# A change to a kernel

A Trainium2 kernel in raw Bass. Each change is traced through the code before it is run; then its result is given, and at the end why.

## The inputs

From the reference program:

~~~python
D_MODEL = 1024
BATCH = 1
SEQ = 2048
DEPTH = 1
DEC_BATCH = 8
DEC_SEQ = 1
PAST_LEN = 2048
PAGE_SIZE = 128
HEAD_DIM_A = 64
N_HEADS_A = D_MODEL // 128
N_KV_A = N_HEADS_A // 4
GROUP_A = N_HEADS_A // N_KV_A
WIDTH_A = N_HEADS_A * HEAD_DIM_A
WINDOW = 128
BLOCK_Q = 128
ROT_DIM = HEAD_DIM_A // 4
ROPE_THETA = 500000.0
HEAD_DIM_B = 128
N_HEADS_B = D_MODEL // 256
WIDTH_B = N_HEADS_B * HEAD_DIM_B
CHUNK_B = 64
EPS = 1e-6
PROJ_SIZES = [WIDTH_A, N_KV_A * HEAD_DIM_A, N_KV_A * HEAD_DIM_A, WIDTH_A,
              WIDTH_B, WIDTH_B, WIDTH_B, WIDTH_B]
D_IN = sum(PROJ_SIZES)
SPLIT_POINTS = [int(s) for s in np.cumsum(PROJ_SIZES)[:-1]]
kernel_name = 'hybrid_swa_sink_hgrn2_gated_merge_adaln_step'
_drawn_inputs = setup_inputs
def setup_inputs(seed: int = 0) -> dict:
    key = jax.random.key(seed)
    ks = jax.random.split(key, 24)
    f32 = jnp.float32
    nrm = lambda k, shape, s: jax.random.normal(k, shape, f32) * s
    D = D_MODEL
    return {
        'x_prompt': nrm(ks[0], (BATCH, SEQ, D), 1.0),
        'x_sample': nrm(ks[1], (DEC_BATCH, DEC_SEQ, D), 1.0),
        'cache_win_k': nrm(ks[2], (DEPTH, DEC_BATCH, WINDOW, N_KV_A, HEAD_DIM_A), 1.0),
        'cache_win_v': nrm(ks[3], (DEPTH, DEC_BATCH, WINDOW, N_KV_A, HEAD_DIM_A), 1.0),
        'state_hgrn': nrm(ks[4], (DEPTH, DEC_BATCH, N_HEADS_B, HEAD_DIM_B, HEAD_DIM_B), 0.3),
        'c_prompt': nrm(ks[5], (BATCH, D), 1.0),
        'c_sample': nrm(ks[6], (DEC_BATCH, D), 1.0),
        'w_ada': nrm(ks[7], (DEPTH, D, 3 * D), 0.5 * D ** -0.5),
        'b_ada': nrm(ks[8], (DEPTH, 3 * D), 0.02),
        'norm_g': 1.0 + nrm(ks[9], (DEPTH, D), 0.05),
        'w_in': nrm(ks[10], (DEPTH, D, D_IN), D ** -0.5),
        'q_norm_g': 1.0 + nrm(ks[11], (DEPTH, HEAD_DIM_A), 0.05),
        'k_norm_g': 1.0 + nrm(ks[12], (DEPTH, HEAD_DIM_A), 0.05),
        'sinks': nrm(ks[13], (DEPTH, N_HEADS_A), 0.5),
        'lb_logits': nrm(ks[14], (DEPTH + 1, WIDTH_B), 0.5),
        'o_norm_g': 1.0 + nrm(ks[15], (DEPTH, HEAD_DIM_B), 0.05),
        'w_merge': nrm(ks[16], (DEPTH, D, 2 * D), D ** -0.5),
        'b_merge': nrm(ks[17], (DEPTH, 2 * D), 0.1),
        'w_proj_a': nrm(ks[18], (DEPTH, WIDTH_A, D), WIDTH_A ** -0.5),
        'w_proj_b': nrm(ks[19], (DEPTH, WIDTH_B, D), WIDTH_B ** -0.5),
        'w_out': nrm(ks[20], (DEPTH, D, D), D ** -0.5),
    }
def setup_inputs(seed=0):
    import zlib
    import numpy as np
    out = dict(_drawn_inputs(seed))
    spreads = {}
    factors = {'q_norm_g': 27.185, 'sinks': 200.0, 'o_norm_g': 5.297, 'b_merge': 6.126}
    for name, (base, spread) in spreads.items():
        noise = np.random.default_rng([zlib.crc32(name.encode()), seed]).standard_normal(out[name].shape)
        drawn = base * np.exp(spread * noise) if base else spread * noise
        out[name] = __import__('jax').numpy.asarray(drawn.astype(out[name].dtype))
    for name, factor in factors.items():
        out[name] = (out[name] * factor).astype(out[name].dtype)
    return out
~~~

## The kernel

This version passes the check below. Parts that the changes do not touch are left out, as marked.

~~~python
import numpy as np
import concourse.bass as bass
from concourse import mybir
from contextlib import ExitStack
F32, F32R, I32, U8 = mybir.dt.float32, mybir.dt.float32r, mybir.dt.int32, mybir.dt.uint8
ALU, ACT, AX = mybir.AluOpType, mybir.ActivationFunctionType, mybir.AxisListType
D, SEQ, NS = 1024, 2048, 8
TB, NIT = 512, 4
P, KT, NT = 128, D // 128, TB // 128
HB = 4
DH, G, M4 = 64, 2, 4
EPS = 1e-6
NEG = -1e30
C_QA, C_KA, C_VA, C_ZA, C_QB, C_FB, C_IB, C_ZB = 0, 512, 640, 768, 1280, 1792, 2304, 2816
V_ADA, V_NG, V_BM, V_LB0, V_LB1, V_OG, NV = 0, 24, 32, 48, 52, 56, 57
def _merges():
    out = [(c, j) for j in range(4) for c in ("ga", "gb")]
    for j in range(8):
        out += [("pa", j), ("pb", j)] + ([("ga", j + 2), ("gb", j + 2)] if 1 < j < 6 else [])
    return out
UNITS = ([("B", t) for t in range(NT)] + [("A", t) for t in range(NT)] + [("za", m) for m in range(4)]
         + [("f", h) for h in range(4)] + [("qb", h) for h in range(4)] + [("ib", t) for t in range(NT)] + [("zb", h) for h in range(4)]
         + _merges()
         + [(o, t) for o in ("o0", "o1", "o2") for t in range(NT)])
NU = len(UNITS)
UIX = {u: n for n, u in enumerate(UNITS)}
OUT_COLS = {"o0": (0, 3), "o1": (3, 3), "o2": (6, 2)}
BLOCKS = ([("q", 3), ("k", 0), ("v", 0)] + [("q", m) for m in range(3)] + [("za", m) for m in range(4)]
# ... lines 29 to 31 left out
NB = len(BLOCKS)
BIX = {u: n for n, u in enumerate(BLOCKS)}
NSLOT, NRAW = 6, 3
SLOT = [n % NSLOT for n in range(22)] + [4, 5, 0, 1]
SLOT[18:22] = [0, 1, 2, 3]
SLOT += [(3 + n) % NSLOT for n in range(24)] + [3, 4, 5, 0, 1, 2, 3, 4]
def unit_blocks(u):
    kind, j = UNITS[u]
    if kind == "A":
        return [BIX[("q", m)] for m in range(3)]
    if kind == "B":
        return [BIX[("q", 3)], BIX[("k", 0)], BIX[("v", 0)]]
    if kind == "ib":
        return [BIX[("ib", h)] for h in range(4)]
    if kind in OUT_COLS:
        c, n = OUT_COLS[kind]
        return [BIX[("out", c + i)] for i in range(n)]
    return [BIX[("pa" if kind == "pb" else kind, j)]]
FIRST_UNIT, FINAL_UNIT = {}, {}
# ... lines 51 to 54 left out
GROUPS = {0: [["q3", "k0", "v0"], ["q0", "q1", "q2"], ["za0", "za1", "za2", "za3"], ["f0", "f1", "f2", "f3"],
# ... lines 56 to 60 left out
GROUPS = {it: [[BIX[(n[:-1], int(n[-1]))] for n in g] for g in gs] for it, gs in GROUPS.items()}
EARLY = {BIX[n]: v for n, v in {("q", 3): .5, ("k", 0): .5, ("v", 0): 1, ("q", 0): 2, ("q", 1): 2.5,
                                ("q", 2): 3}.items()}
OUT_AT = (60, 60.5, 61, 62, 62.5, 63.5, 65, 66)
SPOT, HOLDER, ATTACH, BURST_AT = [], [], {}, {}
COST = {"A": 3, "B": 3, "pa": 2, "pb": 2, "o0": 3, "o1": 3, "o2": 2}
BEGIN = [0]
# ... lines 68 to 95 left out
SIDE, USES, BANK, PARTS = {}, {b: [] for b in ("XA", "XB", "XC", "XD")}, {}, {}
def put(it, u, hf, task, a, bank=None, key=None):
    SIDE.setdefault((it, u, hf), []).append((task, a, bank, key or (it, task, a)))
for _t in range(NT):
    BANK[(-1, "xT", _t)] = "XB" if _t % 2 else "XA"
    USES[BANK[(-1, "xT", _t)]].append((-1, "xT", _t))
SAMPLE_SLOT = {}
S_AT = (18, 20, 23, 26, 28, 31, 33, 36, 38)
def at_half(it, n, *rest):
    put(it, n // 2, n % 2, *rest)
put(0, 0, 0, "xturn", 3)
for it in range(NIT):
    if it == 0:
        put(0, 3, 0, "gm", 0, "XA")
# ... lines 110 to 173 left out
for it in range(NIT):
    for u in range(NU):
        for hf in (0, 1):
# ... lines 177 to 182 left out
USE = {key: n for b in USES for n, key in enumerate(USES[b])}
TH = {(c, j): j for c in ("za", "f", "zb") for j in range(4)}
# ... lines 185 to 192 left out
SEMS = (["D0_full", "D1_full", "D0_free", "D1_free"] + [f"X{c}_{w}" for c in "ABCD" for w in ("full", "free")]
        + [f"w_in{n}" for n in range(NRAW)] + ["w_hi", "w_lo", "burst", "th_full", "kk", "sq", "ssq", "qa", "k_sc",
           "lvl", "at0", "smax", "p_exp", "p_norm", "kst", "on", "yf", "yh", "yl", "x_in0", "x_in1", "xst", "rstd",
           "xn", "h_hi", "h_lo", "grow", "s_rows", "s_th", "s_sq8", "s_sc", "s_exp", "s_p", "ckv",
           "s_f", "esel", "s_sq", "s_yb", "s_y", "s_o", "s_win", "s_st_out", "xsr"]
        + [f"xr{t}" for t in range(NT)] + [f"out{t}" for t in range(NT)] + [f"s_st{b}" for b in range(NS)]
        + [f"ada{k}" for k in range(KT)] + [f"gw{p}" for p in range(4)]
        + ["p_late", "p_load0", "p_load1", "p_load2", "p_load3", "p_load4", "p_c", "p_T", "p_xs", "p_mod", "p_vec", "p_lb", "p_exp0", "p_rows", "p_scale", "p_x2",
           "p_x3", "p_bg", "fin", "act_step", "dve_step", "pool_step"])
class Eng:
    def __init__(self, eng, own, sems):
        self.e, self.own, self.sems = eng, own, sems
        self.n, self.seen, self.at = {}, {}, None
    def wait_ge(self, name, n):
        if n > self.seen.get(name, 0):
            self.e.wait_ge(self.sems[name], n)
            self.seen[name] = n
    def done(self, ins, name=None, at=None, by=1):
        name = name or self.own
        self.n[name] = self.n.get(name, 0) + by
        ins.then_inc(self.sems[name], by)
        self.at = (name, at or self.n[name])
    def settle(self):
        self.wait_ge(*self.at)
    def unit_full(self, it, u):
        self.wait_ge(f"D{u % 2}_full", (it * NU + u) // 2 + 1)
    def unit_left(self, it, kind, j):
        u = UIX[(kind, j)]
        self.wait_ge(f"D{u % 2}_free", (it * NU + u) // 2 + 1)
    def leave(self, ins, it, u):
        self.done(ins, f"D{u % 2}_free", (it * NU + u) // 2 + 1)
    def full(self, *key):
        self.wait_ge(f"{BANK[key]}_full", USE[key] + 1)
    def freed(self, *key):
        self.wait_ge(f"{BANK[key]}_free", USE[key] + 1)
    def free(self, ins, *key):
        self.done(ins, f"{BANK[key]}_free", USE[key] + 1)
def build(nc, A, O):
    ctx = ExitStack()
    with ctx:
        def sb(name, shape, dt=F32):
            return ctx.enter_context(nc.sbuf_tensor(name, shape, dt))
        ident, ones = sb("ident", [P, P]), sb("ones", [P, P])
# ... lines 236 to 239 left out
        sel, gm = misc[:, 0:9], misc[:, 9:11]
        gain4 = sb("gain4", [P, 4, DH])
        vec = sb("vec", [P, NV])
        sink_b, sink_s = sb("sink_b", [P, 8]), sb("sink_s", [8, 1])
        shift, gscale = sb("shift", [P, KT, 9]), sb("gscale", [P, KT, 9])
# ... lines 245 to 254 left out
        h_hi, h_lo = sb("h_hi_t", [P, KT, TB], F32R), sb("h_lo_t", [P, KT, TB], F32R)
# ... lines 256 to 259 left out
        AT = R1[:, :].rearrange("p (h n) -> p h n", h=HB)
        grow = R1[:, 0:D]
        R2 = sb("p_or_hf", [P, 1024])
        p_t = R2[:, :].rearrange("p (m n) -> p m n", m=M4)
        R3 = sb("PT_or_qa", [P, 1024])
        PT = R3[:, :].rearrange("p (a n) -> p a n", a=2)
        hf = [r[:, :].rearrange("p (k n) -> p k n", k=KT) for r in (R2, R3)]
# ... lines 267 to 272 left out
        hS, yS = sb("hS_or_yS", [P, KT, 32]), sb("cT_or_ab", [P, KT, 32])
# ... lines 274 to 281 left out
        vrow, selbc = kst[0:NV, 0], kst[:, 1]
        first = ExitStack()
        s_st = first.enter_context(nc.sbuf_tensor("s_st", [P, NS, HB * P], F32))
# ... lines 285 to 287 left out
        sza = first.enter_context(nc.sbuf_tensor("silu_za", [P, 4, TB], F32))
        ibtok = first.enter_context(nc.sbuf_tensor("ibtok", [P, NT, HB * P], F32))
        first.close()
        first = ExitStack()
        xr = first.enter_context(nc.sbuf_tensor("xr", [P, NT, D], F32))
# ... lines 293 to 295 left out
        qq = first.enter_context(nc.sbuf_tensor("qq", [P, HB, TB], F32))
        ff = first.enter_context(nc.sbuf_tensor("ff", [P, HB, TB], F32))
        kk = first.enter_context(nc.sbuf_tensor("kk", [P, HB, TB], F32))
        qT = first.enter_context(nc.sbuf_tensor("qT_or_szb", [P, M4, TB], F32))
# ... lines 300 to 302 left out
        def thx(kind, j):
            n = TH[(kind, j)]
            return th[:, n, :] if n < 4 else (R2, R3)[n // 2 - 2][:, TB * (n % 2):TB * (n % 2) + TB]
        def f32(ap):
            return ap.bitcast(F32)
        sm = sb("sm", [P, 688])
        def small(n, start=[0]):
            a = sm[:, start[0]:start[0] + n]
            start[0] += n
            return a
# ... lines 313 to 321 left out
        def part(n, start=[0]):
            a = sS[:, start[0]:start[0] + n]
            start[0] += n
            return a
# ... lines 326 to 333 left out
        pb = {}
        for b, w in (("D0", 512), ("D1", 512), ("XA", 1024), ("XB", 1024), ("XC", 512), ("XD", 512)):
            pb[b] = ctx.enter_context(nc.psum_tensor(f"ps_{b}", [P, w], F32))
        XA, XB, XC, XD = (pb[b] for b in ("XA", "XB", "XC", "XD"))
        S = {n: ctx.enter_context(nc.semaphore("s_" + n)) for n in SEMS}
        def flat(t, n):
            return t.rearrange("p h n -> p (h n)")[:, 0:n]
        ada = [flat(t, 2 * D) for t in (qq[:, :, :], ff[:, :, :], kk[:, :, :], qT[:, :, :], sza[:, :, :],
                                        ibtok[:, :, :], s_st[:, 0:4], th[:, :, :])]
        gate_w = [ada[k].rearrange("p (k n) -> p k n", k=2) for k in (1, 2, 4, 5)]
        x_p = [x_t[:, 0], x_t[:, 1]] + [s_st[:, 4 + 2 * n:6 + 2 * n].rearrange("p a n -> p (a n)") for n in (0, 1)]
        mod_rows = ada[0]
        cT = yS
        xs_row = R3[0:8, :]
# ... lines 348 to 375 left out
        for it in (0, 1):
# ... lines 377 to 382 left out
        def _(sp):
            s = Eng(sp, "none", S)
            def load(dst, src, name, **kw):
                s.done(sp.dma_start(dst, src, **kw), name, by=16)
            load(ident[:, :], A["c_ident"], "p_load0")
            load(misc[:, :], A["c_misc"], "p_load0")
            load(R2[0:8, :], A["c_sample"], "p_load0")
            load(R2[8:9, :], A["c_prompt"], "p_load0")
            def ada_load(k):
                load(ada[k], A["w_ada"][0, P * k:P * k + P, 0:2 * D], f"ada{k}")
            ada_load(0), ada_load(1)
            load(x_p[0], x[0:P, :], "x_in0")
            load(x_p[1], x[P:2 * P, :], "x_in1")
            load(xs_row, xs, "p_load1")
            for r0, r1, n in ((V_ADA, V_NG, "b_ada"), (V_NG, V_BM, "norm_g"), (V_BM, V_LB0, "b_merge"),
                              (V_LB0, V_OG, "lb_logits")):
                load(vrow[r0:r1], A[n].rearrange("a (r c) -> (a r) c", c=P), "p_load1")
            load(vrow[V_OG:NV], A["o_norm_g"], "p_load1")
            ada_load(2), ada_load(3)
            load(x_p[2], x[2 * P:3 * P, :], "p_x2")
            load(x_p[3], x[3 * P:4 * P, :], "p_x3")
            for k in range(4, KT):
                ada_load(k)
            def weights(n):
                if n >= NRAW:
                    s.wait_ge("w_lo", n - NRAW + 1)
                    if n - NRAW in bursts:
                        s.wait_ge(*bursts[n - NRAW])
                for dst, src in block_dmas(n):
                    load(dst, src, f"w_in{n % NRAW}")
            def x_tile(it, t):
                load(x_t[:, t % 2], x[(it + 1) * TB + P * t:(it + 1) * TB + P * t + P, :], f"x_in{t % 2}")
# ... lines 415 to 486 left out
                    load(O[1][:, 0, :], rowsS[:, 0:D], "fin")
            for n in range(NRAW):
                weights(n)
            load(ones[:, :], A["c_ones"], "p_load2")
            load(eye32[:, :], A["c_eye32"], "p_load2")
            load(lm_in, A["c_lmask"], "p_load2")
            load(rope[:, :, :], A["c_rope"].rearrange("p (t n) -> p t n", n=24), "p_load3")
            for n in range(4):
                load(gain4[:, n, :], A["q_norm_g" if n < 2 else "k_norm_g"].broadcast_to([P, DH]), "p_load3")
            for p in range(4):
                s.wait_ge("p_mod", (1, 2, 3, 3)[p])
                load(gate_w[p], A["w_ada"][0, 2 * P * p:2 * P * p + 2 * P, 2 * D:3 * D].rearrange(
                    "(k p) n -> p k n", p=P), f"gw{p}")
            load(amask[:, :], A["c_amask"], "p_load4")
            load(sink_b[:, :], A["sinks"].broadcast_to([P, 8]), "p_load4")
            load(sink_s[:, :], A["sinks"].rearrange("a h -> h a"), "p_load4", allow_slow_non_contiguous=True)
# ... lines 503 to 521 left out
        def _(pe):
            mm, tr = nc.tensor.matmul, nc.tensor.transpose
            s = Eng(pe, "none", S)
            s.wait_ge("p_load0", 64)
            for k in range(KT):
                ins = tr(XA[:, 9 * k:9 * k + 9], R2[0:9, P * k:P * k + P], ident[0:9, 0:9])
            s.done(ins, "p_T")
            s.wait_ge("p_c", 1)
            for p in range(4):
                for k in (2 * p, 2 * p + 1):
                    s.wait_ge(f"ada{k}", 16)
                for n, b in enumerate(("D0", "D1", "XC", "XD")):
                    for k in (2 * p, 2 * p + 1):
                        r = slice(32 * (k % 4), 32 * (k % 4) + 32)
                        ins = mm(pb[b][r, :], cT[:, k, :], ada[k][:, 512 * n:512 * n + 512], start=k < 4, stop=k >= 4)
                s.done(ins, "p_mod")
                if p == 0:
                    s.wait_ge("p_load1", 16 * 6)
                    s.done(tr(XB[:, 512:512 + NV], vrow, ident[0:NV, 0:NV]), "p_T")
            s.wait_ge("p_vec", 1)
            def x_turn(it, t, src):
                key = (it, "xT", t)
                bank = pb[BANK[key]]
                s.wait_ge(f"{BANK[key]}_free", USE[key])
                s.wait_ge("xn", 4 * (it + 1) + t + 1)
                for k in range(KT):
                    ins = tr(bank[:, P * k:P * k + P], src[:, P * k:P * k + P], ident[:, :])
                s.done(ins, f"{BANK[key]}_full")
            x_turn(-1, 0, x_p[0]), x_turn(-1, 1, x_p[1])
            s.wait_ge("p_rows", 4)
            s.wait_ge("p_xs", 1)
            for k in range(KT):
                tr(pb["D1"][:, NS * k:NS * k + NS], xs_row[:, P * k:P * k + P], ident[0:NS, 0:NS])
            for n in range(2 * KT):
                ins = mm(pb["D0"][:, 9 * n:9 * n + 9], mod_rows[:, P * n:P * n + P], sel, start=True, stop=True)
            s.done(ins, "p_T")
            x_turn(-1, 2, x_p[2])
            def dense(it, u, hf_):
                kind, j = UNITS[u]
                blocks = unit_blocks(u)
                bank = pb[f"D{u % 2}"]
                s0, nb = SLOT[blocks[0]], len(blocks)
                if hf_ == 0:
                    s.wait_ge(f"D{u % 2}_free", (it * NU + u) // 2)
                    s.wait_ge("w_lo", it * NB + blocks[-1] + 1)
                    if u < NT:
                        s.wait_ge("h_lo", 4 * it + u + 1)
                    if u == 1:
                        s.wait_ge("p_scale", 1)
                    if (kind, j) == ("pa", 0):
                        s.wait_ge("yl", 16 * it + 4)
                    if (kind, j) == ("pb", 0):
                        s.wait_ge("yl", 16 * it + 8)
                hi, lo, k0, nk = h_hi, h_lo, 0, KT
                if kind == "pa":
                    hi, lo, nk = ya_hi, ya_lo, 4
                elif kind == "pb":
                    hi, lo, k0, nk = yb_hi, yb_lo, 4, 4
                elif kind in OUT_COLS:
                    hi, lo = y_hi, y_lo
                for k in range(hf_ * nk // 2, (hf_ + 1) * nk // 2):
                    if u == 60:
                        s.wait_ge("yl", 16 * it + 9 + k)
                    for r, (w, a) in enumerate(((w_hi, hi), (w_hi, lo), (w_lo, hi))):
                        go, end = (k == 0 and r == 0), (k == nk - 1 and r == 2)
                        if kind in ("A", "B", "ib", *OUT_COLS):
                            ins = mm(bank[:, 0:P * nb].rearrange("p (n c) -> p n c", c=P), a[:, k, P * j:P * j + P],
                                     w[:, s0:s0 + nb, k, :], start=go, stop=end)
                        else:
                            ins = mm(bank[:, :], w[:, s0, k0 + k, :], a[:, k, :], start=go, stop=end)
                if hf_:
                    s.done(ins, f"D{u % 2}_full")
            def side(it, task, a, key):
# ... lines 595 to 606 left out
                if task == "gm":
                    for p in range(4):
                        s.wait_ge(f"gw{p}", 16)
                        for n in range(2):
                            for k in (2 * p, 2 * p + 1):
# ... lines 612 to 614 left out
                elif task == "gb":
                    s.wait_ge("grow", 1)
                    s.wait_ge("p_late", 1)
                    for n in range(2):
                        ins = mm(bank[:, 512 * n:512 * n + 512], selbc, grow[:, 512 * n:512 * n + 512],
# ... lines 620 to 624 left out
                elif task == "bu":
                    n = it * NB + a
                    s.wait_ge("p_scale", 1)
                    s.wait_ge(f"w_in{n % NRAW}", came[n])
                    c = [b_ for _, b_ in PARTS[key]].index(a)
# ... lines 630 to 782 left out
        def _(act):
            fn = nc.scalar.activation
            s = Eng(act, "act_step", S)
            def split_hi(n):
                s.wait_ge(f"w_in{n % NRAW}", came[n])
                if HOLDER[n] >= 0:
                    s.unit_full(*divmod(HOLDER[n], NU))
                s.done(fn(w_hi[:, SLOT[n % NB]], w_raw[:, n % NRAW], ACT.Copy), "w_hi")
            def squares(src, t, junk):
                for c in range(2):
                    s.wait_ge("xst", s.n.get("xst", 0))
                    s.done(fn(junk, src[:, 512 * c:512 * c + 512], ACT.Square,
                              accum_out=xst[:, 2 * t + c:2 * t + c + 1]), "xst")
            def scale_x(it, t, src):
                s.wait_ge("rstd", it + 2)
                s.done(fn(src, src, ACT.Copy, scale=rst[:, t:t + 1]), "xn")
            def h_high(it, t):
                if it >= 0 and t == 0:
                    s.unit_full(it, UIX[("gb", 7)])
                s.freed(it, "xT", t)
                s.done(fn(h_hi[:, :, P * t:P * t + P], hf[t % 2], ACT.Copy), "h_hi")
            s.wait_ge("x_in0", 16)
            squares(x_p[0], 0, srow[:, :])
            s.wait_ge("x_in1", 16)
            squares(x_p[1], 1, srow[:, :])
            s.wait_ge("p_x2", 16)
            squares(x_p[2], 2, srow[:, :])
            s.wait_ge("p_x3", 16)
            squares(x_p[3], 3, srow[:, :])
            s.wait_ge("p_lb", 1)
            s.done(fn(lbt[:, 1:3, :], lbt[:, 1:3, :], ACT.Exp), "p_exp0")
            for t in range(NT):
                scale_x(-1, t, x_p[t])
            s.wait_ge("p_mod", 4)
            s.done(fn(mod_rows[:, 512:1024], pb["D1"][:, :], ACT.Copy), "p_rows")
            s.done(fn(mod_rows[:, 1536:2048], XD[:, :], ACT.Copy), "p_rows")
            for n in ATTACH[-1]:
                split_hi(n)
            h_high(-1, 0)
            h_high(-1, 1)
            h_high(-1, 2)
            h_high(-1, 3)
            def evac(it, u):
                kind, j = UNITS[u]
                bank = pb[f"D{u % 2}"]
                if kind in ("pa", "pb", *OUT_COLS):
                    return
                s.unit_full(it, u)
                if (kind, j) in TH:
                    dst = thx(kind, j)
                    if (it, kind, j) in TH_PREV:
                        it0, k0, j0 = TH_PREV[(it, kind, j)]
                        if k0 == "f":
                            s.wait_ge("kk", 4 * it0 + j0 + 1)
                        else:
                            s.unit_left(it0, {"ga": "pa", "gb": "pb"}.get(k0, k0), j0)
                    if kind == "za":
                        s.wait_ge("ssq", 8 * it + 8)
                    if (kind, j) == ("ga", 0):
                        s.freed(it, "PV", 7)
                if kind == "f":
                    s.leave(fn(dst, bank[:, :], ACT.Tanh, scale=0.5), it, u)
                elif kind in ("ga", "gb"):
                    c = 8 * (kind == "gb") + j
                    s.leave(fn(dst, bank[:, :], ACT.Tanh, scale=0.5, bias=bm_half[:, c:c + 1]), it, u)
                elif kind in ("za", "zb"):
                    s.done(fn(dst, bank[:, :], ACT.Tanh, scale=0.5), "th_full")
                elif kind == "qb":
                    s.leave(fn(qq[:, j, :], bank[:, :], ACT.Copy), it, u)
                elif kind == "ib":
                    for t in range(NT):
                        s.wait_ge(f"out{t}", 16 * it)
                    s.leave(fn(ibtok[:, j, :], bank[:, :], ACT.Copy), it, u)
                elif kind in ("A", "B"):
                    n = 8 * it + j + 4 * (kind == "A")
                    if it and n % 8 == 0:
                        s.unit_left(it - 1, "pb", 7)
                    s.wait_ge("ssq", n - 1)
                    w = 384 if kind == "A" else 256
                    ins = fn(sqt[:, j % 2, 0:w], bank[:, 0:w], ACT.Square)
                    if kind == "B":
                        ins = fn(vtok[:, 1 + j, :], bank[:, 256:384], ACT.Copy)
                    s.done(ins, "sq")
            def high(dst, n):
                s.done(fn(dst, yf[:, n % 2, :] if dst.shape[-1] == TB else
                          yf[:, n % 2, :].rearrange("p (m n) -> p m n", m=4), ACT.Copy), "yh", n + 1)
# ... lines 869 to 974 left out
        def _(dve):
# ... lines 976 to 978 left out
            def do(ins, name=None):
                s.done(ins, name)
                s.settle()
            def leave(ins, it, u):
                s.leave(ins, it, u)
                s.settle()
            def free(ins, *key):
                s.free(ins, *key)
                s.settle()
            def bear():
                v.memset(idle[:, :], 0.0)
            def rsqrt(out, a, t, u):
                do(ts(t.bitcast(I32), a.bitcast(I32), 1, None, ALU.logical_shift_right))
                do(ts(out.bitcast(I32), t.bitcast(I32), -1.0, float(0x5F3759DF), ALU.mult, ALU.add))
                for _ in range(3):
                    do(tt(t, out, out, ALU.mult))
                    do(tt(u, t, a, ALU.mult))
                    do(ts(t, u, -0.5, 1.5, ALU.mult, ALU.add))
                    do(tt(out, out, t, ALU.mult))
            def rotate(q, row, n):
                x16 = q[:, :, 0:16].rearrange("p n (c d) -> p n c d", c=2)
                np_ = q.shape[0]
                r1, r2 = rt1[0:np_, 0:n], rt2[0:np_, 0:n]
                row = row[0:np_]
                s.done(tt(r1, x16, row[:, 0:8].unsqueeze(1).unsqueeze(1).broadcast_to([np_, n, 2, 8]), ALU.mult))
                for c in range(2):
                    s.done(tt(r2[:, :, c, :], x16[:, :, 1 - c, :],
                              row[:, 8 + 8 * c:16 + 8 * c].unsqueeze(1).broadcast_to([np_, n, 8]), ALU.mult))
                s.settle()
                return tt(x16, r1, r2, ALU.add)
            def wide(c0, n):
                return vec[:, c0:c0 + KT].unsqueeze(2).broadcast_to([P, KT, n])
            def row_scales(it):
                s.wait_ge("xst", 8 * (it + 2))
                do(tt(xw3, xst[:, 0:8:2], xst[:, 1:8:2], ALU.add))
                do(ts(xw3, xw3, 1.0 / D, EPS, ALU.mult, ALU.add))
                rsqrt(rst, xw3, xw1, xw2)
                do(ts(rst, rst, 1.0, None, ALU.mult), "rstd")
            def modulate(it, t):
                s.full(it, "xT", t)
                s.wait_ge("h_lo", 4 * (it + 1) + t - 1)
                bank = pb[BANK[(it, "xT", t)]]
                for k in range(KT):
                    ins = ts(hf[t % 2][:, k, :], bank[:, P * k:P * k + P], gscale[:, k, 8:9], shift[:, k, 8:9],
                             ALU.mult, ALU.add)
                free(ins, it, "xT", t)
            s.done(v.memset(hS[:, :, :], 0.0))
            do(v.memset(cT[:, :, :], 0.0))
            s.wait_ge("p_T", 1)
            s.done(cp(cT[:, :, 0:9], XA[:, 0:72].rearrange("p (k b) -> p k b", k=KT)), "p_c")
            s.wait_ge("p_load1", 16 * 6)
            n8 = slice(0, NS)
            for c in range(2):
                s.done(v.bn_stats(bst[n8, c, :], xs_row[:, 512 * c:512 * c + 512]))
            s.settle()
            bear()
# ... lines 1035 to 1037 left out
            rsqrt(rs8[n8], u8[n8], t8[n8], mv[n8, 0:1])
            do(ts(xs_row, xs_row, rs8[n8], None, ALU.mult), "p_xs")
            s.wait_ge("p_T", 2)
            do(cp(vec[:, :], XB[:, 512:512 + NV]), "p_vec")
            lb0, lb1 = vec[:, V_LB0:V_LB1], vec[:, V_LB1:V_OG]
            do(tt(lbt[:, 0, :], lb0, lb1, ALU.max))
            s.done(tt(lbt[:, 1, :], lb0, lbt[:, 0, :], ALU.subtract))
            do(tt(lbt[:, 2, :], lb1, lbt[:, 0, :], ALU.subtract), "p_lb")
            row_scales(-1)
            s.done(v.memset(state[:, :, :], 0.0))
            s.done(v.memset(kT[:, 0:P], 0.0))
            s.done(v.memset(vtok[:, 0, :], 0.0))
            s.done(ts(bm_half[:, :], vec[:, V_BM:V_LB0], 0.5, None, ALU.mult))
            s.done(ts(og_half[:, :], vec[:, V_OG:NV], 0.5, None, ALU.mult))
            s.wait_ge("p_exp0", 1)
            do(tt(lbt[:, 3, :], lbt[:, 1, :], lbt[:, 2, :], ALU.add))
            do(v.reciprocal(lbt[:, 3, :], lbt[:, 3, :]))
# ... lines 1055 to 1059 left out
            do(tt(fb[:, :], lbt[:, 4, :], fs[:, :], ALU.add))
            s.wait_ge("p_mod", 4)
            s.done(cp(mod_rows[:, 0:512], pb["D0"][:, :]), "p_rows")
            s.done(cp(mod_rows[:, 1024:1536], XC[:, :]), "p_rows")
            s.wait_ge("p_T", 3)
            mods = [pb["D0"][:, 72 * c:72 * c + 72].rearrange("p (k b) -> p k b", k=KT) for c in (0, 1)]
            s.done(tt(shift[:, :, :], mods[0], wide(V_ADA, 9), ALU.add))
            do(tt(gscale[:, :, :], mods[1], wide(V_ADA + KT, 9), ALU.add))
            do(stt(gscale[:, :, :], gscale[:, :, :], 1.0, wide(V_NG, 9), ALU.add, ALU.mult))
            modulate(-1, 0)
            modulate(-1, 1)
            do(tt(hS[:, :, 0:NS], pb["D1"][:, 0:NS * KT].rearrange("p (k b) -> p k b", k=KT), gscale[:, :, 0:NS],
                  ALU.mult))
            do(tt(hS[:, :, 0:NS], hS[:, :, 0:NS], shift[:, :, 0:NS], ALU.add), "p_scale")
            modulate(-1, 2)
            modulate(-1, 3)
            s.wait_ge("p_load2", 48)
            s.done(cp(lmask[:, :, :].rearrange("p l n -> p (l n)"), lm_in))
            s.wait_ge("p_load3", 16 * 5)
            def evac(it, u):
                kind, j = UNITS[u]
# ... lines 1081 to 1139 left out
            def blocks(a, w):
                r = a[:, :, 0:TB].rearrange("p h (n c r) -> p h n c r", c=2, r=w)
                return r[:, :, :, 0, :], r[:, :, :, 1, :]
            def yf_slot(n):
                s.wait_ge("yl", n - 1)
                return yf[:, n % 2, :].rearrange("p (m n) -> p m n", m=4)
            def side(it, task, a, key):
# ... lines 1147 to 1206 left out
                elif task == "S":
                    t, mp = divmod(a, 2)
                    c = P if (it, t) == (0, 0) else 0
                    if a == 0:
                        s.wait_ge("h_lo", 4 * it + 4)
                        s.wait_ge("p_load4", 48)
                    if a >= 1:
                        s.full(it, "PT", a - 1)
# ... lines 1215 to 1366 left out
            for it in range(NIT):
                for u in range(NU):
                    if (it, u) == (1, 0):
                        s.wait_ge("h_lo", 8)
                        do(cp(esel, ident[0:8, 0:8].unsqueeze(2).broadcast_to([8, 8, P])), "esel")
                    for hf_ in (0, 1):
                        tasks = SIDE.get((it, u, hf_), [])
                        early = [x_ for x_ in tasks if hf_ and x_[0] in ("PV", "norm")]
                        for task, a, _, key in early:
# ... lines 1376 to 1382 left out
        def _(pool):
            g_ = nc.gpsimd
            s = Eng(pool, "pool_step", S)
            def split_lo(n):
                s.wait_ge("w_hi", n + 1)
                c = SLOT[n % NB]
                for k in range(0, KT, 2):
                    ins = g_.tensor_tensor(w_lo[:, c, k:k + 2], w_raw[:, n % NRAW, k:k + 2], f32(w_hi[:, c, k:k + 2]),
                                           ALU.subtract)
                s.done(ins, "w_lo")
            def h_low(it, t):
                s.wait_ge("h_hi", 4 * (it + 1) + t + 1)
                c = slice(P * t, P * t + P)
                for k in range(0, KT, 2):
                    ins = g_.tensor_tensor(h_lo[:, k:k + 2, c], hf[t % 2][:, k:k + 2], f32(h_hi[:, k:k + 2, c]), ALU.subtract)
                s.done(ins, "h_lo")
            def low(dst, hi, n):
                s.wait_ge("yh", n + 1)
                src = yf[:, n % 2, :]
                if dst.shape[-1] != TB:
                    src = src.rearrange("p (m n) -> p m n", m=4)
                s.done(g_.tensor_tensor(dst, src, f32(hi), ALU.subtract), "yl", n + 1)
            for n in ATTACH[-1]:
                split_lo(n)
            for t in range(NT):
                h_low(-1, t)
            for it in range(NIT):
                for u in range(NU):
                    for hf_ in (0, 1):
# ... lines 1412 to 1466 left out
OUTS = [(1, SEQ, D), (NS, 1, D), (1, 1, P, G, DH), (1, 1, P, G, DH), (1, 1, HB, P, P),
        (1, NS, P, G, DH), (1, NS, P, G, DH), (1, NS, HB, P, P)]
INS = ["x_prompt", "x_sample", "cache_win_k", "cache_win_v", "state_hgrn", "c_prompt", "c_sample", "w_ada",
       "b_ada", "norm_g", "w_in", "q_norm_g", "k_norm_g", "sinks", "lb_logits", "o_norm_g", "w_merge",
       "b_merge", "w_proj_a", "w_proj_b", "w_out"]
def kernel(**inputs):
    import concourse.bacc as bacc
    from concourse.bass_utils import run_bass_kernel_spmd
    nc = bacc.Bacc("TRN2", target_bir_lowering=False, num_devices=1, dynamic_dma_scratch_size=1024)
    arrays = {n: np.ascontiguousarray(inputs[n]) for n in INS}
    arrays.update(constants())
    aps = {n: nc.dram_tensor(f"in_{n}", a.shape, mybir.dt.from_np(a.dtype), kind="ExternalInput").ap()
           for n, a in arrays.items()}
    outs = [nc.dram_tensor(f"out_{n}_dram", s, F32, kind="ExternalOutput").ap() for n, s in enumerate(OUTS)]
    build(nc, aps, outs)
    r = run_bass_kernel_spmd(nc, [{f"in_{n}": a for n, a in arrays.items()}], core_ids=[0])
    return tuple(r.results[0][f"out_{n}_dram"] for n in range(len(OUTS)))
~~~

## The check

Each version is built for the chip and then run in the instruction-level simulator with its race detector on. The run must end, and the outputs must be finite and agree with the reference within bounds. A version can fail by a data race, a semaphore race, a deadlock, NaN or inf, wrong values, a read of memory that it has not written, or a refusal by the build. The simulator fills memory that was never written with NaN and refuses most reads of bytes that still belong to an earlier tile. The race detector takes semaphore waits and drains, with what follows from them, as order. Queue order serves between TensorE's matmuls and transposes, except in the row-tile case below; on another engine it does not order a compute instruction's write after an earlier compute instruction's read, whatever the distance. It also counts as data races, when nothing orders them, two engines on one PSUM bank and 32-partition quadrant, reads included; two matmuls from different row tiles of one tiling mode into one bank and quadrant; and two Pool instructions in which different Q7 cores both read or both write the same 16 partitions, the cores being counted from each operand's start partition. A wait on an engine's compute instruction covers its earlier compute instructions. Most reads of SBUF or PSUM bytes last written under another tensor's name are refused, padding included.

## Change 1, to the kernel above

~~~diff
--- before.py
+++ after.py
@@ -103,7 +103,8 @@
 S_AT = (18, 20, 23, 26, 28, 31, 33, 36, 38)
 def at_half(it, n, *rest):
     put(it, n // 2, n % 2, *rest)
-put(0, 0, 0, "xturn", 3)
+put(0, 0, 0, "xturn", 2)
+put(0, 0, 1, "xturn", 3)
 for it in range(NIT):
     if it == 0:
         put(0, 3, 0, "gm", 0, "XA")
@@ -196,9 +197,11 @@
            "xn", "h_hi", "h_lo", "grow", "s_rows", "s_th", "s_sq8", "s_sc", "s_exp", "s_p", "ckv",
            "s_f", "esel", "s_sq", "s_yb", "s_y", "s_o", "s_win", "s_st_out", "xsr"]
         + [f"xr{t}" for t in range(NT)] + [f"out{t}" for t in range(NT)] + [f"s_st{b}" for b in range(NS)]
-        + [f"ada{k}" for k in range(KT)] + [f"gw{p}" for p in range(4)]
-        + ["p_late", "p_load0", "p_load1", "p_load2", "p_load3", "p_load4", "p_c", "p_T", "p_xs", "p_mod", "p_vec", "p_lb", "p_exp0", "p_rows", "p_scale", "p_x2",
+        + [f"ada{k}" for k in range(2 * KT)] + [f"gw{p}" for p in range(4)]
+        + ["p_late", "p_load0", "p_load1", "p_load2", "p_load3", "p_load4", "p_c", "p_T", "p_xs", "p_mod", "hm", "p_vec", "p_lb", "p_exp0", "p_rows", "p_scale", "p_x2",
            "p_x3", "p_bg", "fin", "act_step", "dve_step", "pool_step"])
+def h_tiles(it, t):
+    return 8 + 4 * it + t + 1 if it >= 0 else 2 * t + 2
 class Eng:
     def __init__(self, eng, own, sems):
         self.e, self.own, self.sems = eng, own, sems
@@ -388,21 +391,18 @@
             load(misc[:, :], A["c_misc"], "p_load0")
             load(R2[0:8, :], A["c_sample"], "p_load0")
             load(R2[8:9, :], A["c_prompt"], "p_load0")
-            def ada_load(k):
-                load(ada[k], A["w_ada"][0, P * k:P * k + P, 0:2 * D], f"ada{k}")
-            ada_load(0), ada_load(1)
-            load(x_p[0], x[0:P, :], "x_in0")
-            load(x_p[1], x[P:2 * P, :], "x_in1")
+            def ada_load(k, h):
+                load(ada[k].rearrange("p (s h n) -> p s h n", s=2, h=2)[:, :, h],
+                     A["w_ada"][0, P * k:P * k + P, 0:2 * D].rearrange("p (s h n) -> p s h n", s=2, h=2)[:, :, h], f"ada{KT * h + k}")
+            for t in range(NT):
+                load(x_p[t], x[P * t:P * t + P, :], ("x_in0", "x_in1", "p_x2", "p_x3")[t])
             load(xs_row, xs, "p_load1")
             for r0, r1, n in ((V_ADA, V_NG, "b_ada"), (V_NG, V_BM, "norm_g"), (V_BM, V_LB0, "b_merge"),
                               (V_LB0, V_OG, "lb_logits")):
                 load(vrow[r0:r1], A[n].rearrange("a (r c) -> (a r) c", c=P), "p_load1")
             load(vrow[V_OG:NV], A["o_norm_g"], "p_load1")
-            ada_load(2), ada_load(3)
-            load(x_p[2], x[2 * P:3 * P, :], "p_x2")
-            load(x_p[3], x[3 * P:4 * P, :], "p_x3")
-            for k in range(4, KT):
-                ada_load(k)
+            for k in range(KT):
+                ada_load(k, 0)
             def weights(n):
                 if n >= NRAW:
                     s.wait_ge("w_lo", n - NRAW + 1)
@@ -487,6 +487,8 @@
                     load(O[1][:, 0, :], rowsS[:, 0:D], "fin")
             for n in range(NRAW):
                 weights(n)
+            for k in range(KT):
+                ada_load(k, 1)
             load(ones[:, :], A["c_ones"], "p_load2")
             load(eye32[:, :], A["c_eye32"], "p_load2")
             load(lm_in, A["c_lmask"], "p_load2")
@@ -494,7 +496,7 @@
             for n in range(4):
                 load(gain4[:, n, :], A["q_norm_g" if n < 2 else "k_norm_g"].broadcast_to([P, DH]), "p_load3")
             for p in range(4):
-                s.wait_ge("p_mod", (1, 2, 3, 3)[p])
+                s.wait_ge("p_mod", (5, 6, 7, 7)[p])
                 load(gate_w[p], A["w_ada"][0, 2 * P * p:2 * P * p + 2 * P, 2 * D:3 * D].rearrange(
                     "(k p) n -> p k n", p=P), f"gw{p}")
             load(amask[:, :], A["c_amask"], "p_load4")
@@ -527,18 +529,24 @@
                 ins = tr(XA[:, 9 * k:9 * k + 9], R2[0:9, P * k:P * k + P], ident[0:9, 0:9])
             s.done(ins, "p_T")
             s.wait_ge("p_c", 1)
-            for p in range(4):
-                for k in (2 * p, 2 * p + 1):
-                    s.wait_ge(f"ada{k}", 16)
-                for n, b in enumerate(("D0", "D1", "XC", "XD")):
+            def ada_half(h):
+                for p in range(4):
                     for k in (2 * p, 2 * p + 1):
-                        r = slice(32 * (k % 4), 32 * (k % 4) + 32)
-                        ins = mm(pb[b][r, :], cT[:, k, :], ada[k][:, 512 * n:512 * n + 512], start=k < 4, stop=k >= 4)
-                s.done(ins, "p_mod")
-                if p == 0:
-                    s.wait_ge("p_load1", 16 * 6)
-                    s.done(tr(XB[:, 512:512 + NV], vrow, ident[0:NV, 0:NV]), "p_T")
-            s.wait_ge("p_vec", 1)
+                        s.wait_ge(f"ada{KT * h + k}", 16)
+                    for n, b in (((0, "D0"), (2, "XC")), ((1, "D1"), (3, "XD")))[h]:
+                        for k in (2 * p, 2 * p + 1):
+                            r = slice(32 * (k % 4), 32 * (k % 4) + 32)
+                            ins = mm(pb[b][r, :], cT[:, k, :], ada[k][:, 512 * n:512 * n + 512], start=k < 4, stop=k >= 4)
+                    s.done(ins, "p_mod")
+            def turn_rows(h):
+                bank, c = ((pb["D0"], 0), (XC, P))[h]
+                for i in range(8):
+                    n = 4 * h + i % 4 + 8 * (i // 4)
+                    ins = mm(bank[:, c + 9 * i:c + 9 * i + 9], mod_rows[:, P * n:P * n + P], sel, start=True, stop=True)
+                s.done(ins, "p_T")
+            s.wait_ge("p_load1", 16 * 6)
+            s.done(tr(XD[:, 0:NV], vrow, ident[0:NV, 0:NV]), "p_T")
+            ada_half(0)
             def x_turn(it, t, src):
                 key = (it, "xT", t)
                 bank = pb[BANK[key]]
@@ -548,14 +556,15 @@
                     ins = tr(bank[:, P * k:P * k + P], src[:, P * k:P * k + P], ident[:, :])
                 s.done(ins, f"{BANK[key]}_full")
             x_turn(-1, 0, x_p[0]), x_turn(-1, 1, x_p[1])
-            s.wait_ge("p_rows", 4)
+            s.wait_ge("p_rows", 2)
             s.wait_ge("p_xs", 1)
             for k in range(KT):
-                tr(pb["D1"][:, NS * k:NS * k + NS], xs_row[:, P * k:P * k + P], ident[0:NS, 0:NS])
-            for n in range(2 * KT):
-                ins = mm(pb["D0"][:, 9 * n:9 * n + 9], mod_rows[:, P * n:P * n + P], sel, start=True, stop=True)
-            s.done(ins, "p_T")
-            x_turn(-1, 2, x_p[2])
+                tr(XC[:, NS * k:NS * k + NS], xs_row[:, P * k:P * k + P], ident[0:NS, 0:NS])
+            turn_rows(0)
+            s.wait_ge("p_vec", 1)
+            ada_half(1)
+            s.wait_ge("p_rows", 4)
+            turn_rows(1)
             def dense(it, u, hf_):
                 kind, j = UNITS[u]
                 blocks = unit_blocks(u)
@@ -564,10 +573,8 @@
                 if hf_ == 0:
                     s.wait_ge(f"D{u % 2}_free", (it * NU + u) // 2)
                     s.wait_ge("w_lo", it * NB + blocks[-1] + 1)
-                    if u < NT:
-                        s.wait_ge("h_lo", 4 * it + u + 1)
-                    if u == 1:
-                        s.wait_ge("p_scale", 1)
+                    if it and u < NT:
+                        s.wait_ge("h_lo", h_tiles(it - 1, u))
                     if (kind, j) == ("pa", 0):
                         s.wait_ge("yl", 16 * it + 4)
                     if (kind, j) == ("pb", 0):
@@ -579,6 +586,8 @@
                     hi, lo, k0, nk = yb_hi, yb_lo, 4, 4
                 elif kind in OUT_COLS:
                     hi, lo = y_hi, y_lo
+                if it == 0 and u < NT:
+                    s.wait_ge("h_lo", (1, 3, 2, 4, 5, 6, 7, 8)[2 * u + hf_])
                 for k in range(hf_ * nk // 2, (hf_ + 1) * nk // 2):
                     if u == 60:
                         s.wait_ge("yl", 16 * it + 9 + k)
@@ -801,6 +810,10 @@
                     s.unit_full(it, UIX[("gb", 7)])
                 s.freed(it, "xT", t)
                 s.done(fn(h_hi[:, :, P * t:P * t + P], hf[t % 2], ACT.Copy), "h_hi")
+            def h_high_half(t, q):
+                s.freed(-1, "xT", t) if q else s.wait_ge("hm", t + 1)
+                k = slice(4 * q, 4 * q + 4)
+                s.done(fn(h_hi[:, k, P * t:P * t + P], hf[t % 2][:, k], ACT.Copy), "h_hi")
             s.wait_ge("x_in0", 16)
             squares(x_p[0], 0, srow[:, :])
             s.wait_ge("x_in1", 16)
@@ -809,19 +822,18 @@
             squares(x_p[2], 2, srow[:, :])
             s.wait_ge("p_x3", 16)
             squares(x_p[3], 3, srow[:, :])
+            for t in range(NT):
+                scale_x(-1, t, x_p[t])
             s.wait_ge("p_lb", 1)
             s.done(fn(lbt[:, 1:3, :], lbt[:, 1:3, :], ACT.Exp), "p_exp0")
-            for t in range(NT):
-                scale_x(-1, t, x_p[t])
-            s.wait_ge("p_mod", 4)
-            s.done(fn(mod_rows[:, 512:1024], pb["D1"][:, :], ACT.Copy), "p_rows")
-            s.done(fn(mod_rows[:, 1536:2048], XD[:, :], ACT.Copy), "p_rows")
             for n in ATTACH[-1]:
                 split_hi(n)
-            h_high(-1, 0)
-            h_high(-1, 1)
-            h_high(-1, 2)
-            h_high(-1, 3)
+            h_high_half(0, 0), h_high_half(1, 0)
+            s.wait_ge("p_mod", 8)
+            s.done(fn(mod_rows[:, 512:1024], pb["D1"][:, :], ACT.Copy), "p_rows")
+            h_high_half(0, 1), h_high_half(1, 1)
+            for t in (2, 3):
+                h_high_half(t, 0), h_high_half(t, 1)
             def evac(it, u):
                 kind, j = UNITS[u]
                 bank = pb[f"D{u % 2}"]
@@ -1016,16 +1028,36 @@
                 do(ts(rst, rst, 1.0, None, ALU.mult), "rstd")
             def modulate(it, t):
                 s.full(it, "xT", t)
-                s.wait_ge("h_lo", 4 * (it + 1) + t - 1)
+                s.wait_ge("h_lo", h_tiles(it, t - 2) if t >= 2 else h_tiles(it - 1, t + 2))
                 bank = pb[BANK[(it, "xT", t)]]
                 for k in range(KT):
                     ins = ts(hf[t % 2][:, k, :], bank[:, P * k:P * k + P], gscale[:, k, 8:9], shift[:, k, 8:9],
                              ALU.mult, ALU.add)
                 free(ins, it, "xT", t)
+            def modulate_half(t, q):
+                s.full(-1, "xT", t)
+                if t >= 2:
+                    s.wait_ge("h_lo", h_tiles(-1, t - 2))
+                bank = pb[BANK[(-1, "xT", t)]]
+                for k in range(4 * q, 4 * q + 4):
+                    ins = ts(hf[t % 2][:, k, :], bank[:, P * k:P * k + P], gscale[:, k, 8:9], shift[:, k, 8:9],
+                             ALU.mult, ALU.add)
+                free(ins, -1, "xT", t) if q else do(ins, "hm")
+            def modulation(h):
+                s.wait_ge("p_T", 3 + h)
+                k = slice(4 * h, 4 * h + 4)
+                bank, c = ((pb["D0"], 0), (XC, P))[h]
+                rows = [bank[:, c + 36 * n:c + 36 * n + 36].rearrange("p (k b) -> p k b", b=9) for n in (0, 1)]
+                b_sh, b_sc, g_n = (vec[:, c0 + 4 * h:c0 + 4 * h + 4].unsqueeze(2).broadcast_to([P, 4, 9])
+                                   for c0 in (V_ADA, V_ADA + KT, V_NG))
+                s.done(tt(shift[:, k, :], rows[0], b_sh, ALU.add))
+                do(tt(gscale[:, k, :], rows[1], b_sc, ALU.add))
+                do(stt(gscale[:, k, :], gscale[:, k, :], 1.0, g_n, ALU.add, ALU.mult))
             s.done(v.memset(hS[:, :, :], 0.0))
             do(v.memset(cT[:, :, :], 0.0))
             s.wait_ge("p_T", 1)
             s.done(cp(cT[:, :, 0:9], XA[:, 0:72].rearrange("p (k b) -> p k b", k=KT)), "p_c")
+            row_scales(-1)
             s.wait_ge("p_load1", 16 * 6)
             n8 = slice(0, NS)
             for c in range(2):
@@ -1038,12 +1070,11 @@
             rsqrt(rs8[n8], u8[n8], t8[n8], mv[n8, 0:1])
             do(ts(xs_row, xs_row, rs8[n8], None, ALU.mult), "p_xs")
             s.wait_ge("p_T", 2)
-            do(cp(vec[:, :], XB[:, 512:512 + NV]), "p_vec")
+            do(cp(vec[:, :], XD[:, 0:NV]), "p_vec")
             lb0, lb1 = vec[:, V_LB0:V_LB1], vec[:, V_LB1:V_OG]
             do(tt(lbt[:, 0, :], lb0, lb1, ALU.max))
             s.done(tt(lbt[:, 1, :], lb0, lbt[:, 0, :], ALU.subtract))
             do(tt(lbt[:, 2, :], lb1, lbt[:, 0, :], ALU.subtract), "p_lb")
-            row_scales(-1)
             s.done(v.memset(state[:, :, :], 0.0))
             s.done(v.memset(kT[:, 0:P], 0.0))
             s.done(v.memset(vtok[:, 0, :], 0.0))
@@ -1061,18 +1092,17 @@
             s.wait_ge("p_mod", 4)
             s.done(cp(mod_rows[:, 0:512], pb["D0"][:, :]), "p_rows")
             s.done(cp(mod_rows[:, 1024:1536], XC[:, :]), "p_rows")
-            s.wait_ge("p_T", 3)
-            mods = [pb["D0"][:, 72 * c:72 * c + 72].rearrange("p (k b) -> p k b", k=KT) for c in (0, 1)]
-            s.done(tt(shift[:, :, :], mods[0], wide(V_ADA, 9), ALU.add))
-            do(tt(gscale[:, :, :], mods[1], wide(V_ADA + KT, 9), ALU.add))
-            do(stt(gscale[:, :, :], gscale[:, :, :], 1.0, wide(V_NG, 9), ALU.add, ALU.mult))
-            modulate(-1, 0)
-            modulate(-1, 1)
-            do(tt(hS[:, :, 0:NS], pb["D1"][:, 0:NS * KT].rearrange("p (k b) -> p k b", k=KT), gscale[:, :, 0:NS],
+            modulation(0)
+            modulate_half(0, 0), modulate_half(1, 0)
+            s.wait_ge("p_mod", 8)
+            s.done(cp(mod_rows[:, 1536:2048], XD[:, :]), "p_rows")
+            modulation(1)
+            modulate_half(0, 1), modulate_half(1, 1)
+            do(tt(hS[:, :, 0:NS], XC[:, 0:NS * KT].rearrange("p (k b) -> p k b", k=KT), gscale[:, :, 0:NS],
                   ALU.mult))
             do(tt(hS[:, :, 0:NS], hS[:, :, 0:NS], shift[:, :, 0:NS], ALU.add), "p_scale")
-            modulate(-1, 2)
-            modulate(-1, 3)
+            for t in (2, 3):
+                modulate_half(t, 0), modulate_half(t, 1)
             s.wait_ge("p_load2", 48)
             s.done(cp(lmask[:, :, :].rearrange("p l n -> p (l n)"), lm_in))
             s.wait_ge("p_load3", 16 * 5)
@@ -1208,7 +1238,7 @@
                     t, mp = divmod(a, 2)
                     c = P if (it, t) == (0, 0) else 0
                     if a == 0:
-                        s.wait_ge("h_lo", 4 * it + 4)
+                        s.wait_ge("h_lo", h_tiles(it - 1, 3))
                         s.wait_ge("p_load4", 48)
                     if a >= 1:
                         s.full(it, "PT", a - 1)
@@ -1367,7 +1397,7 @@
             for it in range(NIT):
                 for u in range(NU):
                     if (it, u) == (1, 0):
-                        s.wait_ge("h_lo", 8)
+                        s.wait_ge("h_lo", h_tiles(0, 3))
                         do(cp(esel, ident[0:8, 0:8].unsqueeze(2).broadcast_to([8, 8, P])), "esel")
                     for hf_ in (0, 1):
                         tasks = SIDE.get((it, u, hf_), [])
@@ -1391,7 +1421,7 @@
                                            ALU.subtract)
                 s.done(ins, "w_lo")
             def h_low(it, t):
-                s.wait_ge("h_hi", 4 * (it + 1) + t + 1)
+                s.wait_ge("h_hi", h_tiles(it, t))
                 c = slice(P * t, P * t + P)
                 for k in range(0, KT, 2):
                     ins = g_.tensor_tensor(h_lo[:, k:k + 2, c], hf[t % 2][:, k:k + 2], f32(h_hi[:, k:k + 2, c]), ALU.subtract)
@@ -1404,8 +1434,10 @@
                 s.done(g_.tensor_tensor(dst, src, f32(hi), ALU.subtract), "yl", n + 1)
             for n in ATTACH[-1]:
                 split_lo(n)
-            for t in range(NT):
-                h_low(-1, t)
+            for n, (t, q) in enumerate(((0, 0), (1, 0), (0, 1), (1, 1), (2, 0), (2, 1), (3, 0), (3, 1))):
+                s.wait_ge("h_hi", n + 1)
+                k, c = slice(4 * q, 4 * q + 4), slice(P * t, P * t + P)
+                s.done(g_.tensor_tensor(h_lo[:, k, c], hf[t % 2][:, k], f32(h_hi[:, k, c]), ALU.subtract), "h_lo")
             for it in range(NIT):
                 for u in range(NU):
                     for hf_ in (0, 1):
~~~

### Trace

**Step 1, hunks.**
- `xturn` 2 goes to (0,0,0) and `xturn` 3 to (0,0,1); both banks are fixed by BANK, XA for even t and XB for odd t.
- SEMS gains 16 `ada` semaphores and `hm`; `h_tiles(it, t)` is new.
- SP: each `ada[k]` loads in two column halves, the second after `weights(0..2)`; gate loads wait `p_mod` 5, 6, 7, 7.
- PE: `ada_half`, `turn_rows`, vector rows now in XD, xs rows in XC, `p_rows` 2 then 4; the `p_scale` wait of unit 1 goes; `h_lo` waits per half.
- ACT: `h_high_half`, `scale_x` before Exp, one `p_rows` copy.
- DVE: `modulate_half`, `modulation`, `row_scales` earlier, XD copied by DVE, hS read from XC.
- The waits in S and esel, and in `h_low`, use `h_tiles`; Pool's prologue emits eight half tiles.

**Step 2, ada columns.** With s=2, h=2, n=512, half 0 is columns 0:512 and 1024:1536, and half 1 is 512:1024 and 1536:2048. `ada_half(0)` reads n=0 and 2, and `ada_half(1)` reads n=1 and 3. Each waits on `ada{KT*h+k}` at 16, a semaphore with one load. Could DVE's writes to `mod_rows` (= `ada[0]`) hit unread rows? Columns 0:512 and 1024:1536 are written after `p_mod` 4, when all half-0 matmuls are done. The other columns are written after `p_mod` 8. Ordered.

**Step 3, gate loads.** `gate_w` uses `ada[1], ada[2], ada[4], ada[5]`. Their last readers are in half 1 at p=0, 1, 2, 2, giving `p_mod` 5, 6, 7, 7. The constants agree. Can SP stall PE here? Half-1 ada loads come before these waits, so no cycle arises.

**Step 4, p_T and p_rows.** `p_T` runs 1 (cT), 2 (vrow), 3 (`turn_rows(0)`), 4 (`turn_rows(1)`), and `modulation(h)` waits 3+h. `p_rows`: DVE gives 1 and 2 after `p_mod` 4. PE waits for 2, then runs `ada_half(1)`. ACT and DVE each add one after `p_mod` 8. Can ACT's increment satisfy the wait for 2? `p_mod` 8 lies behind that wait, so it cannot; the wait for 4 needs all four.

**Step 5, PSUM.**
- XD: vrow at columns 0:57, then `ada_half(1)` after `p_vec`; DVE's XD copy follows `p_mod` 8.
- D0: the copy finishes before `p_rows` 2, `turn_rows(0)` writes 72 columns, and `modulation(0)` waits `p_T` 3. Unit 0 waits `h_lo` 1, which follows `hm` 1 and therefore `modulation(0)`.
- D1: ACT's copy is covered by `p_rows` 4 before unit 1.
- XC: xs columns 0:64, then columns 128:200 after `p_rows` 4. The narrow transposes and the full-height matmuls in XC are separated by that wait, which reaches back through ACT's `p_mod` 8. hS reads XC after `p_T` 4. The next writer of XC is left out; `bu` waits `p_scale`, and no claim is made on others.
- XA and XB: `x_turn` 2 waits for XA's first free, given by `modulate_half(0,1)`; `x_turn` 3 waits for that of `modulate_half(1,1)`.

**Step 6, early stalls.** ACT scales x only after `rstd` 1; DVE runs `row_scales(-1)` directly after `p_c`, needing only the eight `xst`. Exp needs `p_lb`, which DVE reaches through `p_T` 2, issued before `ada_half(0)`. ATTACH may need SP's later weights, behind `p_mod` 7. PE reaches that from `p_rows` 2 and `p_vec`, both DVE's, and `xn`, which ACT gives first. No cycle is visible.

**Step 7, R3 as xs_row and hf[1].** `modulate_half(1,0)` writes R3 after `modulation(0)`, hence after `p_T` 3, and the xs transposes precede that increment on PE. R2's c rows are read before `p_T` 1. Closed.

**Step 8, the half-tile order.** ACT and Pool both go (0,0), (1,0), (0,1), (1,1), (2,0), (2,1), (3,0), (3,1). So `h_lo` is 1 at (0,0), 2 at (1,0), 3 at (0,1) and 4 at (1,1). `dense` uses (1,3,2,4,5,6,7,8), which matches: unit 0's upper half waits for 3.

`h_tiles(-1, t)` is `2 * t + 2`: 2, 4, 6, 8 for t = 0..3. Is 2 the count at which tile 0 is finished? By Pool's list, no: tile 0's upper half is the third increment. For t=1, 4 is right, as are 6 and 8.

**Step 9, who uses the 2.** `modulate_half(t, q)` has `s.wait_ge("h_lo", h_tiles(-1, t - 2))`. For t=2 this waits for 2, for both q=0 and q=1. It overwrites `hf[0]`, that is R2.
- q=0 writes k 0:4. The old readers are ACT's (0,0) and Pool's (0,0), finished at `h_lo` 1. Ordered.
- q=1 writes k 4:8 of the same buffer. The old readers are ACT's `h_high_half(0,1)`, the third `h_hi`, and Pool's third subtract, `hf[t % 2][:, k]` with k 4:8. A wait for 2 reaches only Pool's second subtract, and through it `h_hi` 2. Neither third read is covered.

**Step 10, does another path order it?** `s.full(-1, "xT", 2)` waits for PE's `x_turn` 2. That turn waits for XA's free, which is DVE's own `modulate_half(0,1)`, and for `xn` 3, which ACT gave before any h_hi. `x_turn` 2 is placed at (0,0,0). The wait for `h_lo` 3 sits in `dense` of (0,0,1); PE before that holds at most `h_lo` 1. PE's side dispatch is left out, but the placement puts the turn in the earlier half. DVE's intervening work, hS and the `p_scale` pair, depends on `p_T` 4 and its own results only. `modulate_half(1,1)` has t=1, so it waits for no `h_lo`. The `hm` semaphore runs from DVE to ACT and returns nothing.

So DVE's write of R2 columns 2048 to 4095 bytes is not ordered after ACT's third h_hi read or Pool's third read. The Trainium skill's architecture page describes the engines as independent processors synchronised only by semaphores, so the usual time gap is no order. For t=3 the wait is 4, which covers (1,1); that one holds.

**Step 11, remaining counts.** For it ≥ 0, `h_tiles` is 8+4it+t+1, and the prologue leaves both counts at 8, so `h_low` and iteration 1's waits agree. `modulate(0, 0)` waits `h_tiles(-1, 2)` = 6, exactly tile 2's last. `modulate(0, 1)` waits 8. The S task waits 8 at it 0. The tensor inputs of the half tiles are sliced fp32 patterns in SBUF for Pool and PSUM for DVE, and legal.

**Step 12, weighing.** The finding is a write-after-read on `hf[0]`, k 4:8: DVE's `modulate_half(2, 1)` against ACT's and Pool's third half tile. The missing order holds on every schedule that the printed waits allow, even if values come out right. Only an unseen PE order with `x_turn` 2 behind the second half of unit 0 would close it. The unseen next writer of XC is a lesser doubt, of the same class. The forecast is a data race.

Verdict before the run: it fails with a data race (chance of passing: 12 in 100).

### Result

The version failed with a data race.

~~~text
RaceCondition: Single-core race (core 0)
WRITE(p_or_hf) without proper synchronization with prior op READ(p_or_hf) which is Pool instruction #20, but this WRITE is only synchronized with Pool instructions through #19.
Prior Instruction I-17275 :  PL TensorTensor wait:S[s_h_hi]>=3 out=[dt.float32r@h_lo_t_set+2048:[[4096, 128], [512, 4], [1, 128]]] in=[dt.float32@p_or_hf_set+512:[[1024, 128], [1, 512]], dt.float32@h_hi_t_set+2048:[[4096, 128], [512, 4], [1, 128]]] op=AluOpType.subtract  update:S[s_h_lo]++1
Current Instruction I-13958 : DVE TensorScalarPtr wait:S[s_hm]>=3 out=[dt.float32@p_or_hf_set+512:[[1024, 128], [1, 128]]] in=[dt.float32@ps_XA_set+512:[[1024, 128], [1, 128]], dt.float32@gscale_set+44:[[72, 128], [1, 1]], dt.float32@shift_set+44:[[72, 128], [1, 1]]] op0=AluOpType.mult reverse0=False op1=AluOpType.add reverse1=False apply_transpose=False is_tensor_scalar_addr=False is_scalar_tensor_tensor=False is_tensor_tensor_scan=False negate_second_output=False 
  F
~~~

## Trying a fix

Steps 8 to 10 found this fault. The WRITE at `p_or_hf` +512 is `modulate_half(2, 1)`; Pool #20, waiting `s_h_hi` >= 3, reads those bytes for tile 0's upper half. `h_tiles(-1, 0)` returns 2 where the third `h_lo` is needed.

~~~diff
--- before.py
+++ after.py
@@ -202,5 +202,5 @@
            "p_x3", "p_bg", "fin", "act_step", "dve_step", "pool_step"])
 def h_tiles(it, t):
-    return 8 + 4 * it + t + 1 if it >= 0 else 2 * t + 2
+    return 8 + 4 * it + t + 1 if it >= 0 else (3, 4, 6, 8)[t]
 class Eng:
     def __init__(self, eng, own, sems):
~~~

With 3 for tile 0, `modulate_half(2, 0)` waits for Pool's third subtract, which follows ACT's third copy, so both halves of `hf[0]` are free. That subtract needs only `modulate_half(0, 1)`, earlier on DVE, so no cycle arises. Counts 4, 6 and 8 stay as they were. The remaining risk is a second race that the first hid, at the left-out next writers of `XC` or the reuse of `x_p[2]` after the later `xturn` 2. Chance of passing: 84 in 100.

The patched version passed the check.

The run confirms that count 3 closes the race and shows no second fault; the patched version was not run on a chip. The patch cures the fault and keeps the half tiles. It orders more than it must in one place: `modulate_half(2, 0)` now waits for 3 although its k 0:4 are free at 1. The try's "needs only `modulate_half(0, 1)`" is too narrow: ACT's third copy, for which the third subtract waits, also stands behind ACT's wait for `p_mod` 8 and its copy out of D1. DVE has itself waited for `p_mod` 8 by then, so there is still no cycle. No printed call other than `modulate_half(2, q)` takes `h_tiles(-1, 0)`, so nothing else needs mending.

## Why change 1 failed

A buffer may be overwritten only where every reader of the old bytes is ordered before the write. Where a semaphore count gives that order for a compute reader, it must reach the last reader's increment, that of a later compute instruction of its engine, or one that follows from a wait on either or from an explicit drain of its engine after the read, counted in the order in which the incrementing engine emits. Count 3 carries ACT's read as well, because Pool's third subtract itself waited for `h_hi` 3.

Before the change, one `h_lo` increment covered a whole tile, and `modulate(-1, 2)` waited for 1, which was tile 0 complete.

The Trainium skill's architecture page says that engines synchronise only through semaphores and that unsynced access to one memory is a real hazard. A chip could thus put tile 2 values into tile 0's h_lo or h_hi if DVE ran ahead (not run).

The trace in hindsight. The forecast was right, and by the true cause. Steps 8 to 10 decided it.

Step 1 is false in "SEMS gains 16 `ada` semaphores": KT is 8, so the list goes from 8 to 16 and gains 8. Nothing rested on it.

The message confirms the Pool half of step 10; it does not name the ACT pair, which the code shows equally.

Step 6 rested on left-out ATTACH, step 10 on left-out side dispatch, step 5 on an unseen next writer of XC. The patched version keeps those lines and passes, so for the simulator the doubts of steps 5 and 6 close. The doubt of step 10 is closed by the race message itself, which shows that no unseen order covered the write. Step 10's count of 4 for t=3 stands in the patched version.

To carry over. When tiles are split into halves and interleaved across engines, recount from the consumer's emission order which increment is each buffer's last reader; a closed formula such as `2 * t + 2` may fit every tile but one.
